# A change to a kernel

A Trainium2 kernel in Tile. Each change is traced through the code before it is run; then its result is given, and at the end why.

## The inputs

From the reference program:

~~~python
D_MODEL = 1024
BATCH = 1
SEQ = 512
DEPTH = 1
PLE_DIM = 256
MLA_HEADS = 8
QK_NOPE_DIM = 64
QK_ROPE_DIM = 32
V_HEAD_DIM = 64
Q_LORA_RANK = 384
KV_LORA_RANK = 256
ROPE_THETA = 10000.0
Q_BLOCK = 128
CONV_CHANNELS = 512
CONV_WIDTH = 31
MLA_WIDTH = MLA_HEADS * V_HEAD_DIM
D_MIX = MLA_WIDTH + CONV_CHANNELS
IN_PROJ_DIM = Q_LORA_RANK + KV_LORA_RANK + QK_ROPE_DIM + 2 * CONV_CHANNELS
D_FF = 2816
FFN_CONV_WIDTH = 3
NORM_EPS = 1e-6
DEPTH_2 = 2
N_A_LAYERS = DEPTH_2 // 2
N_B_LAYERS = DEPTH_2 - N_A_LAYERS
N_HEADS = 16
HEAD_DIM = 64
N_KV_GROUPS = 4
HEADS_PER_GROUP = N_HEADS // N_KV_GROUPS
D_FF_2 = 4 * D_MODEL
CONV_WIDTH_2 = 3
CMP_BLOCK = 32
CMP_STRIDE = 16
SEL_BLOCK = 64
SEL_TOP_N = 16
WINDOW = 512
PHI_HIDDEN = 256
N_BUCKETS = 32
MAX_DISTANCE = 128
EPS = 1e-6
NEG_INF = -1e30
FORCED_SCORE = 1e9
_drawn_inputs = setup_inputs
def setup_inputs(seed=0):
    out = dict(first_inputs(seed))
    for name, value in second_inputs(seed + 1).items():
        if name != "x":
            out[name + "_2"] = value
    return out
def setup_inputs(seed=0):
    import zlib
    import numpy as np
    out = dict(_drawn_inputs(seed))
    spreads = {}
    factors = {'g_q_a': 4.992,
     'g_kv_a': 3.269,
     'conv_b': 8.456,
     'conv_ln_b': 18.153,
     'ffn_dw_b': 8.0,
     'g_ple': 2.901,
     'kv_norm_2': 4.213,
     'cmp_pe_k_2': 8.0,
     'cmp_pe_v_2': 4.277,
     'conv_ln_g': 2.925}
    for name, (base, spread) in spreads.items():
        noise = np.random.default_rng([zlib.crc32(name.encode()), seed]).standard_normal(out[name].shape)
        drawn = base * np.exp(spread * noise) if base else spread * noise
        out[name] = __import__('jax').numpy.asarray(drawn.astype(out[name].dtype))
    for name, factor in factors.items():
        out[name] = (out[name] * factor).astype(out[name].dtype)
    return out
~~~

## The kernel

This version passes the check below. Parts that the changes do not touch are left out, as marked.

~~~python
import math
import numpy as np
import concourse.bass as bass
from concourse import mybir
FT = mybir.dt.float32
FR = mybir.dt.float32r
I32 = mybir.dt.int32
OP = mybir.AluOpType
AF = mybir.ActivationFunctionType
PSUM = bass.MemoryType.PSUM
T = 512
D = 1024
KT = D // 128
MH = 8
NH = 16
DFF1 = 2816
FT1 = DFF1 // 128
DFF2 = 4096
EPS = 1e-6
BIG = 1.0e30
CW = 31
ALL = slice(0, T)
HALVES = (slice(0, T // 2), slice(T // 2, T))
CHUNKS = ((0, 3), (3, 5), (5, 7), (7, 8))
_NEXT = [[("q", 0), ("q", 1)], [("k",)], [("v",)], []]
def _with_out(c):
    return [*_NEXT[:2], _NEXT[2] + [("p", c, 0, 4)], _NEXT[3] + [("p", c, 4, 8)]]
TASKS = [*_NEXT, *_with_out(0), *_with_out(1), [], [], [("p", 2, 0, 2)], [("p", 2, 2, 8)]]
PLACE = (2, 0, 0, 0) * 3 + (0, 0, 0, 0)
SPREAD = (0, 0, 8, 16, 24, 30, 30, 30, 30)
_COLS = [("g_mix_pre", 8), ("g_q_a", 3), ("g_kv_a", 2), ("conv_w", 4 * CW), ("conv_b", 4),
# ... lines 32 to 41 left out
NCOL = _n
def _vec(v):
    return np.asarray(v).reshape(-1, 128).T
def _units(w):
    w = np.asarray(w)
    k, m = w.shape
    return np.ascontiguousarray(
        w.reshape(k // 128, 128, m // 128, 128).transpose(2, 1, 0, 3).reshape(m // 128, 128, k))
def _unit(w):
    w = np.asarray(w)
    k, m = w.shape
    return np.ascontiguousarray(w.reshape(k // 128, 128, m).transpose(1, 0, 2).reshape(128, -1))
def _blocks(w):
    w = np.asarray(w)
    m = w.shape[1]
    a = w.reshape(4, 2, 128, m // 256, 2, 128).transpose(3, 4, 1, 2, 0, 5).reshape(m // 256, 2, 2, 128, 512)
    b = [a[:, i, j] for i, j in ((0, 0), (0, 1), (1, 1), (0, 0), (1, 0), (1, 0), (1, 1))]
    return np.ascontiguousarray(np.concatenate(b, 2))
def _buckets():
    dist = np.arange(T, dtype=np.int32)
    logd = np.log(np.maximum(dist, 1).astype(np.float32) / np.float32(16))
    large = 16 + (logd / np.float32(math.log(128 / 16)) * np.float32(16)).astype(np.int32)
    return np.where(dist < 16, dist, np.minimum(large, 31))
def _rope_consts():
    inv = np.float32(10000.0) ** (-np.arange(0, 32, 2, dtype=np.float32) / np.float32(32))
    r = np.zeros((128, 3), np.float32)
    for d in range(32):
        r[d] = (inv[d % 16], math.pi / 2, 1.0)
        r[32 + d] = (inv[d % 16], 0.0, -1.0 if d < 16 else 1.0)
    return r
def _pack(I):
    f = np.float32
    A = {}
# ... lines 75 to 78 left out
    rep = np.zeros((64, 128), f)
# ... lines 80 to 177 left out
def _body(tc, A, out):
    nc = tc.nc
    V, S, P, G = nc.vector, nc.scalar, nc.tensor, nc.gpsimd
    gp = tc.alloc_tile_pool(name="gp", bufs=1, reuse_waits="tile")
    wp = tc.alloc_tile_pool(name="wp", bufs=2, reuse_waits="tile")
    sp = tc.alloc_tile_pool(name="sp", bufs=2, reuse_waits="tile")
# ... lines 184 to 186 left out
    def psum_phase(name, **n):
        if ps[0] is not None:
            ps[0].release()
        ps[0] = tc.alloc_tile_pool(name=name, bufs=1, space=PSUM, reuse_waits="tile") if n else None
        banks.clear()
        banks.update(n)
    def pool(name, bufs=1, right=False):
        return tc.alloc_tile_pool(name=name, bufs=bufs, reuse_waits="tile",
                                  side="right" if right else "left")
    def temp_phase(name, right=True, at=None, **n):
        tp[:] = [at or pool(name, right=right), n]
    def scratch(tag):
        return tp[0].tile([128, T], FT, name=tag, bufs=tp[1][tag])
    def bank(tag):
        return ps[0].tile([128, T], FT, name=tag, bufs=banks[tag])
    x = [gp.tile([128, T], FT, name=f"x{k}") for k in range(KT)]
    cols = gp.tile([128, NCOL], FT, name="cols")
    nc.sync.dma_start(cols[:, :8], A["cols"][:, :8])
    nc.sync.dma_start(x[0], A["x"][0])
    ones = gp.tile([128, 1], FT, name="ones")
    V.memset(ones, 1.0)
    mhalf = gp.tile([128, 4], FT, name="mhalf")
    V.memset(mhalf, -0.5)
    warm = gp.tile([128, 4], FT, name="warm")
    S.activation(warm, mhalf, AF.Square)
    def col(name, i):
        c = _COL0[name] + i
        return cols[:, c:c + 1]
    def unit(src, gain=None, eng=V, pl=None, size=1024, bufs=(2, 2), dst=None, chunks=1):
        n = src.shape[-1]
        pl = pl or wp
        raw = pl.tile([128, size], FT, name="raw", bufs=bufs[0])[:, :n]
        for i in range(chunks):
            a = slice(i * n // chunks, (i + 1) * n // chunks)
            nc.sync.dma_start(raw[:, a], src[:, a])
        if gain is not None:
            r3 = raw.rearrange("p (k c) -> p k c", k=KT)
            c0 = _COL0[gain]
            G.tensor_tensor(r3, r3, cols[:, c0:c0 + KT, None].to_broadcast([128, KT, n // KT]), op=OP.mult)
        hi, lo = dst or (pl.tile([128, size], FR, name=w, bufs=bufs[1])[:, :n] for w in ("whi", "wlo"))
        for i in range(chunks):
            a = slice(i * n // chunks, (i + 1) * n // chunks)
            S.copy(hi[:, a], raw[:, a])
            eng.tensor_tensor(lo[:, a], raw[:, a], hi[:, a], op=OP.subtract)
        return hi, lo
    def split(src, h, l, scale=None, eng=None):
        if scale is None:
            S.copy(h, src)
            (eng or V).tensor_tensor(l, src, h, op=OP.subtract)
        else:
            S.activation(h, src, AF.Copy, scale=scale)
            V.scalar_tensor_tensor(l, src, scale, h, op0=OP.mult, op1=OP.subtract)
        return h, l
    def split_in(pl, tag, src, scale=None, bufs=None, eng=None):
        h = pl.tile([128, T], FR, name=tag + "h", bufs=bufs)
        l = pl.tile([128, T], FR, name=tag + "l", bufs=bufs)
        return split(src, h, l, scale, eng)
    def mm(acc, u, acts, m=128, c0=0, cols_=128, first=True, last=True, ts=None):
        hi, lo = u
        n = len(acts)
        if ts is not None:
            acc, acts = acc[:, ts], [(h[:, ts], l[:, ts]) for h, l in acts]
        for k, (h, l) in enumerate(acts):
            s = slice(k * cols_ + c0, k * cols_ + c0 + m)
            P.matmul(acc, hi[:, s], h, start=first and k == 0, stop=False)
            P.matmul(acc, hi[:, s], l, start=False, stop=False)
            P.matmul(acc, lo[:, s], h, start=False, stop=last and k == n - 1)
    def gemms(us, acts):
        accs = [bank("mm") for _ in us]
        return accs, [lambda a=a, u=u, ts=ts: mm(a, u, acts, ts=ts) for ts in HALVES for a, u in zip(accs, us)]
    def gemm(src, acts, u=None, tag="mm"):
        acc = bank(tag)
        mm(acc, u or unit(src), acts)
        return acc
    B11, B12, B21, B22, T1, T3, T2, T4 = range(8)
    def pair_sums(k, gain, pl, tpl):
        b, s = [pl.tile([128, 1024], FT, name=f"y{p}").rearrange("p (a t) -> p a t", a=4) for p in "hl"]
        for i in range(2):
            S.activation(b[:, 2 * i:2 * i + 2], x[k + i].rearrange("p (a t) -> p a t", a=2), AF.Copy,
                         scale=col(gain, k + i))
        V.tensor_tensor(s[:, 0], b[:, B11], b[:, B12], op=OP.subtract)
        V.tensor_tensor(s[:, 1], b[:, B22], b[:, B12], op=OP.subtract)
        V.scalar_tensor_tensor(s[:, 2], s[:, 0], -1.0, b[:, B22], op0=OP.mult, op1=OP.subtract)
        V.scalar_tensor_tensor(s[:, 3], s[:, 2], -1.0, b[:, B21], op0=OP.mult, op1=OP.subtract)
        return split(s, *(tpl.tile([128, 4, T // 2], FR, name=f"xt{k}{p}") for p in "hl"))
    def slots(tiles, sums):
        return [[p[:, ts] for p in t] for t in tiles for ts in HALVES] + [[p[:, i] for p in sums] for i in range(4)]
    def pair_units(src, pl):
        a, s = [wp.tile([128, 1024], FT, name="raw", bufs=2) for _ in range(2)]
        z = pl.tile([128, 512], FT, name="zraw")
        nc.sync.dma_start(s, src[:, 1024:2048])
        nc.gpsimd.dma_start(s, src[:, 2048:3072], accum_op=OP.add)
        nc.sync.dma_start(a, src[:, :1024])
        nc.sync.dma_start(z, src[:, 3072:])
        ua, us = [split(r, *(wp.tile([128, 1024], FR, name=w, bufs=2) for w in ("whi", "wlo"))) for r in (a, s)]
        uz = split(z, *(pl.tile([128, 512], FR, name=f"z{p}") for p in "hl"))
        uy = [pl.tile([128, 1024], FR, name=f"y{p}") for p in "hl"]
        a = a[:, 512:]
        V.tensor_tensor(z, s[:, 512:], z, op=OP.add)
        split(z, *(p[:, :512] for p in uy))
        V.tensor_tensor(a, z, a, op=OP.add)
        split(a, *(p[:, 512:] for p in uy))
        return ua, us, uy, uz
    def fast_pair(us, xps, pl, fill):
        ua, us_, uy, uz = us
        H = T // 2
        y1 = bank("y1")[:, :H]
        y4 = bank("mm")[:, :H]
        y2 = bank("mm")[:, :H]
        def prod(acc, u, c0, slot, first):
            hi, lo = u
            for j, xp in enumerate(xps):
                h, l = xp[slot]
                s = slice(c0 + 128 * j, c0 + 128 * j + 128)
                P.matmul(acc, hi[:, s], h, start=first and j == 0, stop=False, skip_group_check=True)
                P.matmul(acc, hi[:, s], l, start=False, stop=False, skip_group_check=True)
                P.matmul(acc, lo[:, s], h, start=False, stop=j == 3, skip_group_check=True)
        def copy(acc):
            t = pl.tile([128, H], FT, name="yc", bufs=4)
            S.copy(t, acc)
            return t
        prod(y1, ua, 0, B11, True)
        p1 = copy(y1)
        prod(y4, us_, 0, T1, True)
        p5 = copy(y4)
        prod(y2, ua, 512, B21, True)
        t1 = tmp()
        V.tensor_tensor(t1[:, :H], y2, p1, op=OP.add)
        prod(y1, uy, 0, T2, False)
        u2 = copy(y1)
        prod(y4, uy, 512, B22, False)
        V.tensor_tensor(t1[:, H:], y4, u2, op=OP.add)
        yield t1
        fill()
        prod(y1, us_, 512, T3, False)
        t2 = tmp()
        V.tensor_tensor(t2[:, H:], y1, p5, op=OP.add)
        fill()
        prod(y1, uz, 0, T4, False)
        S.copy(t2[:, :H], y1)
        yield t2
        fill()
        fill()
    class SumSq:
        def __init__(self, n, fast=False, whole=False):
            self.n, self.k, self.sum, self.last, self.fast = n, [0, 0], None, [None, None], fast
            self.whole = whole
        def add(self, src, ts=ALL):
            hs = [i for i in range(2) if ts in (ALL, HALVES[i])]
            k = self.k[hs[0]]
            if k == 0:
                self.sum = self.sum or scratch("ssq")
                S.activation(self.sum[:, ts], src[:, ts], AF.Square)
            else:
                s = scratch("sq")
                S.activation(s[:, ts], src[:, ts], AF.Square)
                if k < self.n - 1 or self.whole:
                    a = self.sum[:, ts]
                    (V if k >= self.n - 2 or self.fast else G).tensor_tensor(a, a, s[:, ts], op=OP.add)
                else:
                    for i in hs:
                        self.last[i] = s
            for i in hs:
                self.k[i] += 1
        def rstd(self, scale=None, ts=ALL):
            p = bank("t")
            b0, n = ts.start // 128, (ts.stop - ts.start) // 128
            for i in range(n):
                b = b0 + i
                tiles = [self.sum] if self.whole else [self.sum, self.last[b // 2]]
                for j, a in enumerate(tiles):
                    P.matmul(p[:, i:i + 1], a[:, b * 128:(b + 1) * 128], ones, start=j == 0, stop=a is tiles[-1])
            mv = sp.tile([128, 4], FT, name="mv")[:, :n]
            if scale is None:
                V.tensor_scalar(mv, p[:, :n], 1.0 / (128 * self.n), EPS, op0=OP.mult, op1=OP.add)
            else:
                scale = scale[:, b0:b0 + n]
                V.scalar_tensor_tensor(mv, p[:, :n], 1.0 / (128 * self.n), scale, op0=OP.mult, op1=OP.mult)
                V.tensor_tensor(mv, mv, scale, op=OP.mult)
                V.tensor_scalar(mv, mv, EPS, None, op0=OP.add)
            y = sp.tile([128, 4], FT, name="y")[:, :n]
            G.tensor_tensor(y, mv, mhalf[:, :n], op=OP.pow)
            a = sp.tile([128, 4], FT, name="a")[:, :n]
            V.tensor_tensor(a, mv, y, op=OP.mult)
            V.tensor_tensor(a, a, y, op=OP.mult)
            V.tensor_scalar(a, a, -0.5, 1.5, op0=OP.mult, op1=OP.add)
            r = sp.tile([128, 4], FT, name="r", bufs=4)[:, :n]
            V.tensor_tensor(r, y, a, op=OP.mult)
            if scale is not None:
                V.tensor_tensor(r, r, scale, op=OP.mult)
            return r
    def rows(c, p=None, ts=ALL):
        p = p or bank("t")
        for i in range((ts.stop - ts.start) // 128):
            a = ts.start + i * 128
            P.transpose(p[:, a:a + 128], c[:, i:i + 1].to_broadcast([128, 128]), ident)
        return p
    def row_tile(c, square=False):
        r = sp.tile([128, T], FT, name="R", bufs=2)
        S.activation(r, rows(c), AF.Square if square else AF.Copy)
        return r
    def rms(tiles, square=False):
        s = SumSq(len(tiles), whole=True)
        for t in tiles:
            s.add(t)
        c = s.rstd()
        return c, row_tile(c, square)
    def tmp():
        return scratch("tmp")
    def softmax(pl, passes, tab, gate, bufs):
        nm = pl.tile([128, 4], FT, name="nm", bufs=bufs)
        rs = pl.tile([128, 4], FT, name="rs", bufs=bufs)
        c = pl.tile([128, 4], FT, name="cf", bufs=bufs)
        w = [None] * 4
        pw = pl.tile([128, 1280], FT, name="pw", bufs=bufs)
# ... lines 402 to 423 left out
    def weigh(pl, w, vst, o, first, last):
        segs = ((0,), (1,), (2, 3)) if first else ((2, 3), (1,), (0,))
        for js in segs:
# ... lines 427 to 434 left out
            h = pl.tile([128, T], FR, name="pth", bufs=3)
            l = pl.tile([128, T], FR, name="ptl", bufs=3)
# ... lines 437 to 442 left out
    def fold(pl, o, dst, par, ts=ALL, copy=S.copy):
        t = pl.tile([128, T], FT, name="fold", bufs=1)
        a, b = (slice(0, 64), slice(64, 128)) if par == 0 else (slice(64, 128), slice(0, 64))
        copy(t[a, ts], o[b, ts])
        V.tensor_tensor(dst[a, ts], o[a, ts], t[a, ts], op=OP.add)
    def post_norm(src, F, gain, xg, scale=None, ts=ALL):
        for k in range(KT):
            t = tmp()[:, ts]
            V.scalar_tensor_tensor(t, src[k][:, ts], col(gain, k), F[:, ts], op0=OP.mult, op1=OP.mult)
            xk = x[k][:, ts]
            (V if k < 4 else G).tensor_tensor(xk, xk, t, op=OP.add)
            split(xk, xg[k][0][:, ts], xg[k][1][:, ts], scale and col(scale, k))
    def parts(pl, n, bufs=None):
        return [[pl.tile([128, T], FR, name=(f"xg{p}" if bufs else f"xg{k}{p}"), bufs=bufs) for p in "hl"]
                for k in range(n)]
    psum_phase("ps0", mm=6, t=2)
    mx = pool("mx")
    qa = [[mx.tile([128, T], FR, name=f"qa{c}{p}") for p in "hl"] for c in range(3)]
    kva = [[mx.tile([128, T], FR, name=f"kva{c}{p}") for p in "hl"] for c in range(2)]
    temp_phase("tp1", right=False, tmp=3, ssq=2, sq=3)
    cp = [mx.tile([128, CW - 1 + T], FT, name=f"cp{c}") for c in range(4)]
    rope = [mx.tile([128, T], FT, name=f"rope{par}") for par in range(2)]
    G.memset(rope[0][:64], 1.0)
    G.memset(rope[1][64:], 1.0)
    for c in range(4):
        G.memset(cp[c][:, :CW - 1], 0.0)
    xgp = pool("xg1", right=True)
    first = [unit(A["w_in"][0], chunks=2)]
    xg = []
    s1 = SumSq(KT, fast=True)
    for k in range(KT):
        if k > 0:
# ... lines 475 to 477 left out
        if k == 2:
            first.append(unit(A["w_in"][1]))
        h, l = (xgp.tile([128, T], FR, name=f"xg{k}{p}") for p in "hl")
        begin = S.activation(h, x[k], AF.Copy, scale=col("g_mix_pre", k))
        V.scalar_tensor_tensor(l, x[k], col("g_mix_pre", k), h, op0=OP.mult, op1=OP.subtract)
        xg.append((h, l))
    with tc.issue_after(begin.ins):
        for k in range(KT):
            s1.add(x[k])
    ident = gp.tile([128, 128], FT, name="ident")
    nc.sync.dma_start(ident, A["ident"])
    r1 = s1.rstd()
    R1 = row_tile(r1)
    mask = gp.tile([128, T], FT, name="mask")
    nc.sync.dma_start(mask, A["mask"])
    conv_y = [None] * 4
    def conv_taps(c, ks=range(CW - 1)):
        with tc.high_priority(offset=-5000):
            for k in ks:
                w = col("conv_w", c * CW + k)
                if c % 2 == 0:
                    t = mx.tile([128, T], FT, name="tap", bufs=2)
                    S.activation(t, cp[c][:, k:k + T], AF.Copy, scale=w)
                    G.tensor_tensor(conv_y[c], conv_y[c], t, op=OP.add)
                else:
                    V.scalar_tensor_tensor(conv_y[c], cp[c][:, k:k + T], w, conv_y[c], op0=OP.mult, op1=OP.add)
    def conv_in(c):
        pg = gemm(A["w_in"][2 * c], xg, first.pop(0) if first else None)
        pa = gemm(A["w_in"][2 * c + 1], xg, first.pop(0) if first else None)
        gt = tmp()
        V.tensor_tensor(gt, pg, R1, op=OP.mult)
        S.activation(gt, gt, AF.Sigmoid)
        V.tensor_tensor(gt, gt, R1, op=OP.mult)
        V.tensor_tensor(cp[c][:, CW - 1:], pa, gt, op=OP.mult)
        conv_y[c] = mx.tile([128, T], FT, name=f"cy{c}")
        S.activation(conv_y[c], cp[c][:, CW - 1:], AF.Identity, bias=col("conv_b", c),
                     scale=col("conv_w", c * CW + CW - 1))
# ... lines 515 to 518 left out
    posi = xgp.tile([64, T], I32, name="posi")
    nc.sync.dma_start(posi, bass.AP(tensor=A["pos"].tensor, offset=A["pos"].offset, ap=[[0, 64], [1, T]]))
    posf = xgp.tile([64, T], FT, name="posf")
    V.tensor_copy(posf, posi)
    rep = gp.tile([64, 128], FT, name="rep")
    nc.sync.dma_start(rep, A["rep"])
    MAGIC = 12582912.0
    C1 = 6.28125
# ... lines 527 to 529 left out
    n = xgp.tile([64, T], FT, name="rn")
# ... lines 531 to 537 left out
    V.tensor_scalar(tb, tb, ph, None, op0=OP.add)
    V.tensor_scalar(tb, tb, 3.1415925, -3.1415925, op0=OP.min, op1=OP.max)
    S.activation(tb, tb, AF.Sin)
    V.tensor_scalar(tb, tb, sg, None, op0=OP.mult)
    S.copy(rope[0][64:], tb)
    sk = SumSq(2)
    for c in range(2):
        acc = gemm(A["w_in"][8 + c], xg)
        sk.add(acc)
        split(acc, *kva[c], col("g_kv_a", c))
    ukr = unit(A["w_kr"])
    acc = bank("mm")
    mm(acc[:64], ukr, xg, m=64, cols_=64)
    kt_ = xgp.tile([64, T], FT, name="kr")
    V.tensor_tensor(kt_, acc[:64], rope[1][:64], op=OP.mult)
    V.tensor_tensor(kt_, kt_, R1[:64], op=OP.mult)
    prep = bank("mm")
    P.matmul(prep, rep, kt_, start=True, stop=True)
    krr = split_in(mx, "krr", prep)
    sq_ = SumSq(3)
    for c in range(3):
        acc = gemm(A["w_in"][10 + c], xg)
        sq_.add(acc)
        split(acc, *qa[c], col("g_q_a", c))
    ck = sk.rstd(r1)
    Fk = row_tile(ck)
    cq = sq_.rstd(r1)
    Fq = row_tile(cq)
    for par in range(2):
        V.scalar_tensor_tensor(rope[par], rope[par], -rope_sc, Fq, op0=OP.mult, op1=OP.mult)
# ... lines 568 to 570 left out
    psum_phase("ps1", mm=3, s=2, t=2, o=1)
    at = pool("at1", right=True)
    ukb = unit(A["w_kb"], dst=[at.tile([128, 1024], FR, name=f"ukb{p}") for p in "hl"])
    uvb = unit(A["w_vb"])
    vt = at.tile([128, 4, MH // 2, 192], FT, name="vt")
    G.memset(vt[:, :, :, 64:128], 0.0)
    for i in range(4):
        acc = bank("mm")
# ... lines 579 to 587 left out
    def weigh1(w, vst, o, par):
        for js in ((0,), (1,), (2, 3)):
# ... lines 590 to 592 left out
            for j in js:
                seg.append((j, n))
                for i in range(j, 4):
                    P.transpose(t[:, n:n + 128], w[i][:, 128 * j:128 * j + 128], ident)
                    n += 128
            p = at.tile([128, T], FT, name="pt", bufs=3)
            S.copy(p[:, :n], t[:, :n])
            for j, a in seg:
                P.matmul(o[:, 128 * j:], vst(j), p[:, a:a + 128 * (4 - j)], start=par == 0 and j == 0,
                         stop=par == 1 and j == 3)
    cs = []
    def conv_norm(part):
        if part == 0:
# ... lines 606 to 610 left out
            for i in range(4):
                P.matmul(p[:, i:i + 1], s12[:, i * 128:(i + 1) * 128], ones, start=True, stop=True)
            mu = sp.tile([128, 4], FT, name="mu")
            V.tensor_scalar(mu, p[:, :4], 1.0 / 512, None, op0=OP.mult)
            MU = tmp()
# ... lines 616 to 619 left out
        else:
            RL = tmp()
            S.copy(RL, rows(ss.rstd()))
            for c in range(4):
                V.tensor_tensor(conv_y[c], conv_y[c], RL, op=OP.mult)
                S.activation(conv_y[c], conv_y[c], AF.Silu, scale=col("conv_ln_g", c), bias=col("conv_ln_b", c))
                h = mx.tile([128, T], FR, name=f"cs{c}")
                l = mx.tile([128, CW - 1 + T], FR, name=f"cp{c}")
                cs.append(split(conv_y[c], h, l[:, :T]))
    ss = SumSq(4, whole=True)
    o1 = []
    accs = {}
    def start_out(m):
        with tc.high_priority(offset=-300):
            accs[m] = bank("mm")
            mm(accs[m], unit(A["w_o"][m][:, :384]), o1[:3], last=False)
    for hp in range(MH // 2):
        acc = bank("mm")
        mm(acc, ukb, kva, c0=128 * hp, cols_=512)
        ka = {}
        kf = at.tile([128, T], FT, name="kf", bufs=1)
        V.tensor_tensor(kf, acc, Fk, op=OP.mult)
        for par in range(2):
            a = slice(0, 64) if par == 0 else slice(64, 128)
            b = slice(64, 128) if par == 0 else slice(0, 64)
            kh = at.tile([128, T], FR, name="kh", bufs=4)
            kl = at.tile([128, T], FR, name="kl", bufs=4)
            split(kf[a], kh[a], kl[a], eng=G if hp else V)
            nc.sync.dma_start(kh[b].bitcast(FT), krr[0][b].bitcast(FT))
            nc.sync.dma_start(kl[b].bitcast(FT), krr[1][b].bitcast(FT))
            ka[par] = (kh, kl)
        o = bank("o")
        for par in range(2):
# ... lines 653 to 658 left out
            qf = at.tile([128, T], FT, name="qf", bufs=1)
            begin = V.tensor_tensor(qf, acc, tq[par], op=OP.mult)
            qh = at.tile([128, T], FR, name="qh", bufs=2)
            ql = at.tile([128, T], FR, name="ql", bufs=2)
# ... lines 663 to 676 left out
        accs[m] = bank("s")
# ... lines 678 to 680 left out
    e = [ep.tile([128, T], FT, name=f"e{k}") for k in range(KT)]
# ... lines 682 to 684 left out
    mix = [cv.tile([128, T], FT, name=f"mix{m}") for m in range(KT)]
    sm = SumSq(8)
    def mixed(m, acc, ts=ALL):
        S.copy(mix[m][:, ts], acc[:, ts])
        sm.add(mix[m], ts)
# ... lines 690 to 692 left out
    def halves_of(u):
        return [[w[:, 512 * i:512 * i + 512] for w in u] for i in range(2)]
# ... lines 695 to 698 left out
        accs[m] = bank(tag)
    F = []
    for ts, ms in zip(HALVES, ((4, 5, 6, 7), (6, 7, 4, 5))):
# ... lines 702 to 709 left out
    for k in range(2):
        t = cv.tile([128, T], FT, name="pin", bufs=2)
# ... lines 712 to 714 left out
    def embed(ms, pl):
        for m in ms:
            u = [pl.tile([128, 256], FR, name=f"up{p}", bufs=2) for p in "hl"]
            S.copy(e[m], gemm(None, pt, unit(A["w_ple_proj"][m], dst=u)))
    u0 = [unit(A[w][0]) for w in ("w_gate", "w_up")]
# ... lines 720 to 724 left out
    xg = parts(xgp, KT, 9)
# ... lines 726 to 728 left out
    u1 = [unit(A[w][1], dst=[up.tile([128, 1024], FR, name=f"{w}{p}") for p in "hl"], eng=G)
          for w in ("w_gate", "w_up")]
    acc0, steps = gemms(u0 + u1[:1], xg)
    F = rows(r, None, HALVES[1])
# ... lines 733 to 736 left out
    ahead = [acc0[:2], acc0[2:]]
# ... lines 738 to 740 left out
    dn = [ff.tile([128, T], FT, name=f"dn{k}") for k in range(KT)]
    def gate_up(f):
        return [gemm(A[w][f], xg) for w in ("w_gate", "w_up")]
    r2, R2 = rms(x)
    sd = SumSq(8)
    for ch in range(3):
        hid = []
        for f in range(8 * ch, min(8 * ch + 8, FT1)):
            pg, pu = ahead.pop(0) if f < 2 else gate_up(f)
            gpad = ff.tile([128, 2 + T], FT, name="gpad", bufs=2)
# ... lines 751 to 758 left out
            V.tensor_tensor(y, pu, y, op=OP.mult)
            hid.append(split_in(ff, "hid", y, bufs=10))
        for m in range(KT if ch < 2 else 3):
            acc = gemm(A[f"w_down{ch}"][m], hid)
            if ch == 0:
                S.copy(dn[m], acc)
# ... lines 765 to 769 left out
    for m in range(3, 8):
        dst = [ff.tile([128, 768], FR, name=f"ud{m}{p}") for p in "hl"] if m < 6 else None
        ud[m] = unit(A["w_down2"][m], dst=dst)
    acc = {m: bank("mm") for m in ud}
    F = []
    for ts, ms in zip(HALVES, (range(3, 8), (6, 7, *range(3, 6)))):
        for m in ms:
            mm(acc[m], ud[m], hid, ts=ts)
            V.tensor_tensor(dn[m][:, ts], acc[m][:, ts], dn[m][:, ts], op=OP.add)
            sd.add(dn[m], ts)
        r = sd.rstd(r2, ts)
        if ts is HALVES[0]:
            F.append(rows(r, None, ts))
    u0 = [unit(A["w_ple_gate"][m]) for m in range(2)]
    u1 = []
    embed(range(4, 8), ff)
    for m in range(2, 4):
        u1.append([unit(A["w_ple_gate"][m][:, 512 * i:512 * i + 512],
                        dst=[ff.tile([128, T], FR, name="hid" + p, bufs=10) for p in "hl"]) for i in range(2)])
    xg = parts(xgp, KT, 9)
    post_norm(dn, F[0], "g_ffn_post", xg, None, HALVES[0])
    ahead = [bank("mm") for _ in u0 + u1]
    def half(a, u, ts):
        if isinstance(u, list):
            mm(a, u[0], xg[:4], last=False, ts=ts)
            mm(a, u[1], xg[4:], first=False, ts=ts)
        else:
            mm(a, u, xg, ts=ts)
    F = rows(r, None, HALVES[1])
    post_norm(dn, F, "g_ffn_post", xg, None, HALVES[1])
    for ts in HALVES:
        for a, u in zip(ahead, u0 + u1):
            half(a, u, ts)
    for m in range(KT):
        se.add(e[m])
    RE = row_tile(se.rstd())
    ff.release()
    def gated(k, acc, e=e):
        t = tmp()
        S.activation(t, acc, AF.Sigmoid)
        V.scalar_tensor_tensor(e[k], e[k], col("g_ple", k), RE, op0=OP.mult, op1=OP.mult)
        V.tensor_tensor(t, t, e[k], op=OP.mult)
        V.tensor_tensor(x[k], x[k], t, op=OP.add)
    sx = SumSq(8, whole=True)
    for m in range(KT):
        gated(m, ahead.pop(0) if ahead else gemm(A["w_ple_gate"][m], xg))
        sx.add(x[m])
    r4 = sx.rstd()
    tp[0].release()
    ep.release()
    temp_phase("tp4", tmp=4, ssq=2, sq=3)
    md = pool("md", right=True)
    xg = parts(xgp, KT, 9)
    for k in range(KT):
        split(x[k], *xg[k], col("norm_mix0", k))
    R4 = row_tile(r4)
    R4s = row_tile(r4, square=True)
    hid = []
    for c in range(KT):
        pc = gemm(A["a_in"][8 + c], xg)
        pu = gemm(A["a_in"][16 + c], xg)
        pb = gemm(A["a_in"][c], xg)
        t = tmp()
        V.tensor_tensor(t, pc, R4s, op=OP.mult)
        gpad = md.tile([128, 2 + T], FT, name="gpad", bufs=2)
# ... lines 835 to 841 left out
        V.tensor_tensor(y, pb, y, op=OP.mult)
        hid.append(split_in(md, "hid", y, bufs=9))
    sx = SumSq(8, whole=True)
    for m in range(KT):
        acc = gemm(A["a_out"][m], hid)
        t = tmp()
        V.tensor_tensor(t, acc, R4, op=OP.mult)
        V.tensor_tensor(x[m], x[m], t, op=OP.add)
        sx.add(x[m])
    def mlp(l, md, xg, r, full, finished, ready=None, ahead=()):
        R = row_tile(r)
        sx = SumSq(8)
        sw = pool(f"sw{l}")
        tpl = pool(f"xt{l}")
        hids = [[None] * 4 for _ in range(8)]
        def hidden_tile(f, acc, op):
            t = tmp()
            V.scalar_tensor_tensor(t, acc, 0.0, R, op0=op, op1=OP.mult)
            S.activation(t, t, AF.Square)
            hids[f // 4][f % 4] = split_in(md, "hid", t, bufs=9)
        def unit2(c, m):
            return unit(A[f"mlp2_{l}_{c}"][m], pl=sw, size=512, bufs=(2, 3))
        def second(c, m):
            acc = gemm(None, hids[c], unit2(c, m))
            V.tensor_tensor(x[m], acc, x[m], op=OP.add)
        xps = [slots(xg[k:k + 2], pair_sums(k, f"norm_mlp{l}", sw, tpl)) for k in range(0, KT, 2)]
        for f in range(4):
            hidden_tile(f, ahead.pop(0) if ahead else gemm(A[f"mlp1_{l}"][f], xg), OP.max)
        for c in range(1, 8):
            fill = [(c - 1, m) for m in range(KT)]
            for p in range(2):
                us = pair_units(A[f"mlp1f_{l}"][2 * c + p], sw)
                for i, t in enumerate(fast_pair(us, xps, md, lambda: second(*fill.pop(0)))):
                    hidden_tile(4 * c + 2 * p + i, t, OP.min if i else OP.max)
        for m in range(full):
            second(7, m)
            if ready:
                ready(m, ALL)
            sx.add(x[m])
        ms = range(full, KT)
        us = {m: unit2(7, m) if m < KT - 1 else unit(A[f"mlp2_{l}_7"][m]) for m in ms}
        accs = {m: bank("mm") for m in ms}
        for ts, order in zip(HALVES, ([*ms], [*ms[-2:], *ms[:-2]])):
            for m in order:
                mm(accs[m], us[m], hids[7], ts=ts)
                V.tensor_tensor(x[m][:, ts], accs[m][:, ts], x[m][:, ts], op=OP.add)
                if ready:
                    ready(m, ts)
                sx.add(x[m], ts)
            finished(sx.rstd(ts=ts), ts)
        tpl.release()
        sw.release()
    xgp.release()
    xgp = pool("xg5")
    xg = parts(xgp, KT)
# ... lines 897 to 899 left out
    R5 = sp.tile([128, T], FT, name="R", bufs=2)
    def shared(m, ts):
        if m == len(xs):
            xs.append([xgp.tile([128, T], FR, name=f"xg{m}{p}") for p in "hl"])
        split(x[m][:, ts], *(p[:, ts] for p in xs[m]))
    def shared_norm(c, ts):
        S.copy(R5[:, ts], rows(c, None, ts)[:, ts])
    r5 = sx.rstd()
    psum_phase("ps2m", y1=2, mm=4, t=2)
    mlp(0, md, xg, r5, 4, shared_norm, shared)
    md.release()
    tp[0].release()
    b2 = pool("b2")
    at = pool("at2")
    def keys(g):
        acc = bank("mm")
        mm(acc, unit(A["w_k"][g], "kv_norm"), xs)
        f = at.tile([128, T], FT, name="pf", bufs=2)
        V.tensor_tensor(f, acc, R5, op=OP.mult)
        kk = []
        h, l = split_in(at, "st", f, bufs=1, eng=G)
        for b in range(2):
            kh = at.tile([128, T], FR, name="kh", bufs=4)
            kl = at.tile([128, T], FR, name="kl", bufs=4)
            for half in range(2):
                nc.sync.dma_start(kh[64 * half:64 * half + 64].bitcast(FT), h[64 * b:64 * b + 64].bitcast(FT))
                nc.sync.dma_start(kl[64 * half:64 * half + 64].bitcast(FT), l[64 * b:64 * b + 64].bitcast(FT))
            kk.append((kh, kl))
        return kk
    def values(g):
        acc = bank("mm")
        mm(acc, unit(A["w_v"][g], "kv_norm"), xs)
        f = at.tile([128, T], FT, name="pf", bufs=2)
        V.tensor_tensor(f, acc, R5, op=OP.mult)
        t = bank("t")
        for i in range(4):
            P.transpose(t[:, 128 * i:128 * i + 128], f[:, 128 * i:128 * i + 128], ident)
        v = at.tile([128, 4, 2, 128], FR, name="vt", bufs=2)
        split(t.rearrange("p (i b d) -> p i b d", i=4, b=2), v[:, :, :, :64], v[:, :, :, 64:])
        return v
    def queries(g, hp):
        acc = bank("mm")
        mm(acc, unit(A["w_q"][2 * g + hp], "norm_mix1"), xs)
        f = at.tile([128, T], FT, name="pf", bufs=2)
        V.scalar_tensor_tensor(f, acc, -0.125, R5, op0=OP.mult, op1=OP.mult)
        h, l = split_in(at, "st", f, bufs=1, eng=G)
        qs = []
        for par in range(2):
            a = slice(64 * par, 64 * par + 64)
            q = at.tile([128, T], FR, name="q", bufs=6)
            nc.sync.dma_start(q[:64].bitcast(FT), h[a].bitcast(FT))
            nc.sync.dma_start(q[64:].bitcast(FT), l[a].bitcast(FT))
            qs.append(q)
        return qs
    kc = [b2.tile([128, 608], FR, name=f"kc{i}") for i in range(2)]
    for t in kc:
        G.memset(t.bitcast(FT), 0.0)
    vz = b2.tile([128, 4, 4, 128], FR, name="vz")
    G.memset(vz.rearrange("p g a b -> p (g a b)").bitcast(FT), 0.0)
    gcol = b2.tile([128, 4, 48], FT, name="gcol")
    anyc = b2.tile([128, 16], FT, name="anyc")
    nc.scalar.dma_start(anyc, A["anyc"])
    maskc = b2.tile([128, T], FT, name="maskc")
    nc.scalar.dma_start(maskc, A["maskc"])
    cl = pool("cl", right=True)
    cm = pool("cm", right=True)
    def raw(s, accs):
        fh = cm.tile([128, 16, 4, 32], FR, name="fh" + s)
        fl = cm.tile([128, 16, 4, 32], FR, name="fl" + s)
# ... lines 969 to 973 left out
        for gp2 in range(2):
            acc = accs()
            r = cm.tile([128, T], FT, name="kvraw")
            V.tensor_tensor(r, acc, R5, op=OP.mult)
            for gg in range(2):
                g = 2 * gp2 + gg
                src = r[64 * gg:64 * gg + 64]
                for par in range(2):
                    for hf in range(2):
                        v = src[:, 16 * hf:16 * hf + 496].rearrange(
                            "p (n k two) -> p k n two", n=31, k=8)[:, :, :, par]
                        dh = fh[64 * par:64 * par + 64, 8 * hf:8 * hf + 8, g, :31]
# ... lines 986 to 989 left out
    def hidden(s, fh, fl, fill):
        acc = bank("s")
        for c in range(8):
            if fill and c % 2 == 0:
                fill.pop(0)()
            u = unit(A[f"phi_{s}1"][c], pl=cm, size=512, bufs=(4, 3))
            for k in range(2):
                h, l = [f[:, 2 * c + k].rearrange("p a b -> p (a b)") for f in (fh, fl)]
                w = slice(256 * k, 256 * k + 256)
                P.matmul(acc[:, :256], h, u[0][:, w], start=c == 0 and k == 0, stop=False)
                P.matmul(acc[:, :256], h, u[1][:, w], start=False, stop=False)
                P.matmul(acc[:, :256], l, u[0][:, w], start=False, stop=c == 7 and k == 1)
        f = cl.tile([128, 256], FT, name="hf")
        S.copy(f, acc[:, :256])
# ... lines 1004 to 1007 left out
        hh = cl.tile([128, 2, 128 * rep_], FR, name="hh" + s)
        hl = cl.tile([128, 2, 128 * rep_], FR, name="hl" + s)
        for m in range(2):
            b = cl.tile([128, 1], FT, name="peb", bufs=2)
            V.tensor_copy(b, t[:, 128 * m + 31:128 * m + 32])
            y = cl.tile([128, 128], FT, name="hy", bufs=2)
# ... lines 1014 to 1020 left out
    def gates():
        u = unit(A["w_g"], "norm_mix1")
        acc = bank("mm")
        mm(acc[:48], u, xs, m=48, cols_=48)
        f = at.tile([128, T], FT, name="pf", bufs=2)[:48]
        V.tensor_tensor(f, acc[:48], R5[:48], op=OP.mult)
        S.activation(f, f, AF.Sigmoid)
        p = bank("t")
        for i in range(4):
            P.transpose(p[:, 48 * i:48 * i + 48], f[:, 128 * i:128 * i + 128], ident[:48, :48])
        V.tensor_copy(gcol.rearrange("p a b -> p (a b)"), p[:, :192])
    ur = [unit(A["w_raw"][i], "kv_norm") for i in range(2)]
    ahead, steps = gemms(ur, xs)
# ... lines 1034 to 1044 left out
    acc = bank("mm")
# ... lines 1046 to 1050 left out
    acc = bank("mm")
# ... lines 1052 to 1064 left out
    cl.release()
    al = pool("al", right=True)
    aw = pool("aw", right=True)
    temp_phase("", at=al, ssq=1, sq=2)
    def compressed(g):
        tb = aw.tile([128, T], FT, name="tc", bufs=1)
        nc.sync.dma_start(tb, A["biasc"][g])
        V.tensor_tensor(tb, maskc, tb, op=OP.subtract)
        s = bank("s")
        for j in range(4):
            for e_ in range(2):
                a = 128 * g + 96 - 32 * j
                P.matmul(s, kc[e_][:, a:a + 128], qs[g][j], start=j + e_ == 0, stop=j + e_ == 4)
        V.tensor_tensor(tb, s, tb, op=OP.add)
        st = bank("t")
        for i in range(4):
            P.transpose(st[:, 128 * i:128 * i + 128], tb[:, 128 * i:128 * i + 128], ident)
        t3 = tb.rearrange("p (a n) -> p a n", n=32)
        s3 = st.rearrange("p (a n) -> p a n", n=32)
        nm = aw.tile([128, 16], FT, name="nmc", bufs=1)
        V.tensor_reduce(nm, s3, axis=mybir.AxisListType.X, op=OP.min)
        V.tensor_tensor(t3, s3, nm[:, :, None].to_broadcast([128, 16, 32]), op=OP.subtract)
        S.activation(tb, tb, AF.Exp, scale=-1.0)
        rs = nm
        V.tensor_reduce(rs, t3, axis=mybir.AxisListType.X, op=OP.add)
        V.reciprocal(rs, rs)
        V.tensor_tensor(rs, rs, anyc, op=OP.mult)
        gc = gcol[:, :, 12 * g:12 * g + 12].rearrange("p i (j b) -> p i j b", b=3)
        r4 = rs.rearrange("p (i j) -> p i j", i=4)
        V.tensor_tensor(r4, r4, gc[:, :, :, 0], op=OP.mult)
        V.tensor_tensor(t3, t3, rs[:, :, None].to_broadcast([128, 16, 32]), op=OP.mult)
        t = bank("t")
        for i in range(4):
            P.transpose(t[:, 128 * i:128 * i + 128], tb[:, 128 * i:128 * i + 128], ident)
        return split_in(aw, "pc", t, bufs=2)
    sx = SumSq(8)
    obs = []
    def project(c, m):
        acc = bank("mm")
        acts = obs[slice(*CHUNKS[c])]
        mm(acc, unit(A[f"b_o{c}"][m], eng=G), acts)
        V.tensor_tensor(x[m], acc, x[m], op=OP.add)
    def head(g, j, of):
        h = 4 * g + j
        tb = aw.tile([128, T], FT, name="tb", bufs=2)
        nc.sync.dma_start(tb, A["bias"][h])
        G.tensor_tensor(tb, mask, tb, op=OP.subtract)
        o = bank("o")
        place = PLACE[4 * g + j]
        def blocks(n):
            if n == place:
                for e_ in range(2):
                    P.matmul(o, vz[:, g, j, :], pcs[g][e_], start=n == 0 and e_ == 0, stop=n == 2 and e_ == 1)
        for b in range(2):
            blocks(b)
            k = kk[g][b]
            w = softmax(aw, ((qs[g][j], k[0]), (qs[g][j], k[1])), tb,
                        lambda i: gcol[:, i, 3 * h + 1 + b:3 * h + 2 + b], 3)
            weigh(aw, w, lambda jt: vt[g][:, jt, b, :], o, b == 0 and place > 0, b == 1 and place < 2)
        blocks(2)
        if h < NH - 1:
            fold(aw, o, of, j % 2)
        return o
    pcs[0] = compressed(0)
    for g in range(4):
        for j in range(4):
            if j % 2 == 0:
                of = aw.tile([128, T], FT, name="of", bufs=1)
            o = head(g, j, of)
            if j % 2 == 1:
                if g < 3 or j < 3:
                    obs.append(split_in(al, "ob", of, bufs=4, eng=G))
            with tc.high_priority(offset=-100):
                for f, *a in TASKS[4 * g + j]:
# ... lines 1139 to 1143 left out
                    else:
                        (kk if f == "k" else vt)[g + 1] = (keys if f == "k" else values)(g + 1)
            if g < 3 and j == 2:
                pcs[g + 1] = compressed(g + 1)
    psum_phase("ps4", y1=2, mm=4, t=2)
    last = unit(A["b_o_last"], eng=G)
    u0 = [unit(A["mlp1_1"][0], eng=G)]
    xg = parts(xgp, KT)
    obs.append([al.tile([128, T], FR, name=f"ob{p}", bufs=4) for p in "hl"])
    for ts in HALVES:
        fold(aw, o, of, 1, ts, copy=V.tensor_copy)
        h, l = (p[:, ts] for p in obs[-1])
        V.tensor_copy(h, of[:, ts])
        V.tensor_tensor(l, of[:, ts], h, op=OP.subtract)
    ahead = steps = None
    for ts in HALVES:
        for m in range(KT):
            acc = bank("t")
            mm(acc, last, obs[-1:], c0=128 * m, cols_=1024, ts=ts)
            xm = x[m][:, ts]
            V.tensor_tensor(xm, acc[:, ts], xm, op=OP.add)
            split(xm, *(p[:, ts] for p in xg[m]), col("norm_mlp1", m))
            sx.add(x[m], ts)
        if not ahead:
            ahead, steps = gemms(u0, xg)
        steps.pop(0)()
    r6 = sx.rstd()
    aw.release()
    al.release()
    at.release()
    b2.release()
    temp_phase("tp5", tmp=4, ssq=2, sq=3)
    md = pool("md5", right=True)
    def finish(c, ts):
        t = [md.tile([128, 2, T // 2], FT, name="hidh", bufs=9) for _ in range(4)]
        for k in range(KT):
            S.activation(t[k // 2][:, k % 2], x[k][:, ts], AF.Copy, scale=col("final_norm", k))
        RF = rows(c, None, ts)[:, ts]
        for k in range(KT):
            tk = t[k // 2]
            V.tensor_tensor(tk[:, k % 2], tk[:, k % 2], RF, op=OP.mult)
            if k % 2:
                (nc.scalar if k == 5 else nc.sync).dma_start(
                    out.rearrange("k p t -> p k t")[:, k - 1:k + 1, ts], tk)
    mlp(1, md, xg, r6, 4, finish, ahead=ahead)
    md.release()
    psum_phase("")
    tp[0].release()
    for p_ in (xgp, sp, wp, gp):
        p_.release()
def kernel(**inputs):
# ... lines 1195 to 1199 left out
    A = {n: nc.dram_tensor(n, a.shape, mybir.dt.from_np(a.dtype), kind="ExternalInput").ap()
         for n, a in arrays.items()}
    out = nc.dram_tensor("out_0_dram", (KT, 128, T), FT, kind="ExternalOutput").ap()
    with _tile.TileContext(nc, schedule_with_timeline_sim=True) as tc:
        _body(tc, A, out)
    r = _run(nc, [arrays], core_ids=[0])
# ... lines 1206 to 1208 left out
~~~

## The check

Each version is built for the chip and then run in the instruction-level simulator with its race detector on. The run must end, and the outputs must be finite and agree with the reference within bounds. A version can fail by a data race, a semaphore race, a deadlock, NaN or inf, wrong values, a read of memory that it has not written, or a refusal by the build. The simulator fills memory that was never written with NaN and refuses most reads of bytes that still belong to an earlier tile. Tile gives a tile its slot at its first write; tiles of one tag take their slots in the order in which the code first writes them, while other ready work may be reordered; a deadlock over slots is found when the kernel is built.

## Change 1, to the kernel above

~~~diff
--- before.py
+++ after.py
@@ -551,14 +551,14 @@
     kt_ = xgp.tile([64, T], FT, name="kr")
     V.tensor_tensor(kt_, acc[:64], rope[1][:64], op=OP.mult)
     V.tensor_tensor(kt_, kt_, R1[:64], op=OP.mult)
-    prep = bank("mm")
-    P.matmul(prep, rep, kt_, start=True, stop=True)
-    krr = split_in(mx, "krr", prep)
     sq_ = SumSq(3)
     for c in range(3):
         acc = gemm(A["w_in"][10 + c], xg)
         sq_.add(acc)
         split(acc, *qa[c], col("g_q_a", c))
+    prep = bank("mm")
+    P.matmul(prep, rep, kt_, start=True, stop=True)
+    krr = split_in(mx, "krr", prep)
     ck = sk.rstd(r1)
     Fk = row_tile(ck)
     cq = sq_.rstd(r1)
@@ -848,47 +848,69 @@
         V.tensor_tensor(t, acc, R4, op=OP.mult)
         V.tensor_tensor(x[m], x[m], t, op=OP.add)
         sx.add(x[m])
-    def mlp(l, md, xg, r, full, finished, ready=None, ahead=()):
-        R = row_tile(r)
-        sx = SumSq(8)
+    def mlp(l, md, xg, sx, full, finished, ready=None, ahead=()):
         sw = pool(f"sw{l}")
         tpl = pool(f"xt{l}")
         hids = [[None] * 4 for _ in range(8)]
-        def hidden_tile(f, acc, op):
+        def half_unit(src, dst=None):
+            return unit(src, pl=sw, size=512, bufs=(2, 3), dst=dst)
+        def first(f):
+            acc = bank("mm")
+            for i in range(2):
+                mm(acc, half_unit(A[f"mlp1_{l}"][f][:, 512 * i:512 * i + 512]), xg[4 * i:4 * i + 4],
+                   first=i == 0, last=i == 1)
+            return acc
+        def pair_weights(c, p):
+            return pair_units(A[f"mlp1f_{l}"][2 * c + p], sw)
+        accs = [ahead.pop(0) if ahead else first(f) for f in range(2)]
+        R = row_tile(sx.rstd())
+        def finished_tile(f, acc, op):
             t = tmp()
             V.scalar_tensor_tensor(t, acc, 0.0, R, op0=op, op1=OP.mult)
             S.activation(t, t, AF.Square)
             hids[f // 4][f % 4] = split_in(md, "hid", t, bufs=9)
-        def unit2(c, m):
-            return unit(A[f"mlp2_{l}_{c}"][m], pl=sw, size=512, bufs=(2, 3))
         def second(c, m):
-            acc = gemm(None, hids[c], unit2(c, m))
+            acc = bank("mm")
+            mm(acc, half_unit(A[f"mlp2_{l}_{c}"][m]), hids[c])
             V.tensor_tensor(x[m], acc, x[m], op=OP.add)
+        for f in range(2):
+            finished_tile(f, accs[f], OP.max)
         xps = [slots(xg[k:k + 2], pair_sums(k, f"norm_mlp{l}", sw, tpl)) for k in range(0, KT, 2)]
-        for f in range(4):
-            hidden_tile(f, ahead.pop(0) if ahead else gemm(A[f"mlp1_{l}"][f], xg), OP.max)
+        us = pair_weights(1, 0)
+        for f in range(2, 4):
+            finished_tile(f, first(f), OP.max)
         for c in range(1, 8):
-            fill = [(c - 1, m) for m in range(KT)]
+            fill = [(c - 1, m) for m in range(KT if c < 7 else full)]
             for p in range(2):
-                us = pair_units(A[f"mlp1f_{l}"][2 * c + p], sw)
-                for i, t in enumerate(fast_pair(us, xps, md, lambda: second(*fill.pop(0)))):
-                    hidden_tile(4 * c + 2 * p + i, t, OP.min if i else OP.max)
+                for i, t in enumerate(fast_pair(us or pair_weights(c, p), xps, md,
+                                                lambda: fill and second(*fill.pop(0)))):
+                    finished_tile(4 * c + 2 * p + i, t, OP.min if i else OP.max)
+                us = None
+        sx = SumSq(8)
         for m in range(full):
             second(7, m)
             if ready:
                 ready(m, ALL)
             sx.add(x[m])
         ms = range(full, KT)
-        us = {m: unit2(7, m) if m < KT - 1 else unit(A[f"mlp2_{l}_7"][m]) for m in ms}
+        us = {}
+        for m in ms:
+            dst = m > full and [wp.tile([128, 1024], FR, name=w, bufs=2) for w in ("whi", "wlo")]
+            us[m] = [half_unit(A[f"mlp2_{l}_{c}"][m], dst and [d[:, 512 * i:512 * i + 512] for d in dst])
+                     for i, c in enumerate((6, 7))]
         accs = {m: bank("mm") for m in ms}
+        r = []
         for ts, order in zip(HALVES, ([*ms], [*ms[-2:], *ms[:-2]])):
             for m in order:
-                mm(accs[m], us[m], hids[7], ts=ts)
+                for i, u in enumerate(us[m]):
+                    mm(accs[m], u, hids[6 + i], first=i == 0, last=i == 1, ts=ts)
                 V.tensor_tensor(x[m][:, ts], accs[m][:, ts], x[m][:, ts], op=OP.add)
                 if ready:
                     ready(m, ts)
                 sx.add(x[m], ts)
-            finished(sx.rstd(ts=ts), ts)
+            r.append(sx.rstd(ts=ts))
+        for i, ts in enumerate(HALVES):
+            finished(r[i], ts)
         tpl.release()
         sw.release()
     xgp.release()
@@ -904,9 +926,8 @@
         split(x[m][:, ts], *(p[:, ts] for p in xs[m]))
     def shared_norm(c, ts):
         S.copy(R5[:, ts], rows(c, None, ts)[:, ts])
-    r5 = sx.rstd()
     psum_phase("ps2m", y1=2, mm=4, t=2)
-    mlp(0, md, xg, r5, 4, shared_norm, shared)
+    mlp(0, md, xg, sx, 5, shared_norm, shared)
     md.release()
     tp[0].release()
     b2 = pool("b2")
@@ -1146,8 +1167,8 @@
             if g < 3 and j == 2:
                 pcs[g + 1] = compressed(g + 1)
     psum_phase("ps4", y1=2, mm=4, t=2)
-    last = unit(A["b_o_last"], eng=G)
-    u0 = [unit(A["mlp1_1"][0], eng=G)]
+    last = unit(A["b_o_last"], dst=[aw.tile([128, 1280], FR, name="pw", bufs=3)[:, :1024] for _ in range(2)])
+    u0 = [unit(A["mlp1_1"][m]) for m in range(2)]
     xg = parts(xgp, KT)
     obs.append([al.tile([128, T], FR, name=f"ob{p}", bufs=4) for p in "hl"])
     for ts in HALVES:
@@ -1167,7 +1188,7 @@
         if not ahead:
             ahead, steps = gemms(u0, xg)
         steps.pop(0)()
-    r6 = sx.rstd()
+        steps.pop(0)()
     aw.release()
     al.release()
     at.release()
@@ -1185,7 +1206,7 @@
             if k % 2:
                 (nc.scalar if k == 5 else nc.sync).dma_start(
                     out.rearrange("k p t -> p k t")[:, k - 1:k + 1, ts], tk)
-    mlp(1, md, xg, r6, 4, finish, ahead=ahead)
+    mlp(1, md, xg, sx, 5, finish, ahead=ahead)
     md.release()
     psum_phase("")
     tp[0].release()
~~~

### Trace

1. Hunks in order.
- H1: the `prep`/`krr` block moves after the `sq_` loop; PSUM tag `mm` in ps0 (6 banks), `kt_` in `xgp`, `krr` in `mx`.
- H2: `mlp` takes the `SumSq` object `sx` in place of `r`. New `first(f)` uses half units in `sw` (tags raw 2, whi/wlo 3, size 512). `rstd` moves inside. `pair_weights(1,0)` is issued early. `fill` is shortened for c=7. The tail uses chunks 6 and 7 per `m`, with `dst` in `wp` whi/wlo (2 slots). `finished` is deferred.
- H3: `r5 = sx.rstd()` is removed; `full` goes from 4 to 5.
- H4: `last` goes into two `pw` tiles of `aw`, now FR; `u0` holds two units in `wp`.
- H5: `r6` is removed; two `steps` run per half.
- H6: `mlp(1, ..., sx, 5, ...)`.

2. H1. The `mm` accumulators are each consumed by `add` and `split` right after their matmuls. `kt_` is in `xgp`, whose release is not among the printed lines before `ck`. `krr` is first read in the `hp` loop, well after the new write.

3. `sx` in `mlp(0)`. The parameter is read by `sx.rstd()` before `sx = SumSq(8)` rebinds it. The object is `SumSq(8, whole=True)`, with `sum` in tp4 tag ssq (2 slots). tp4 is released only after `mlp(0)`. The bank `t` now comes from ps2m (t=2). The new sum takes the second ssq slot. `md` hid has 9 slots, and the earlier hid tiles were consumed by the `a_out` loop.

4. `sx` in `mlp(1)`. Is it read after its pool is released?
- `temp_phase("", at=al, ssq=1, sq=2)` makes `al` the scratch pool.
- `sx = SumSq(8)` is filled in the `for ts in HALVES` loop, so `sx.sum` and `sx.last[0]`, `sx.last[1]` are tiles of `al`.
- The passing code runs `r6 = sx.rstd()` before `al.release()`.
- After the change the order is `aw.release()`, `al.release()`, `at.release()`, `b2.release()`, `temp_phase("tp5", ...)`, `md = pool("md5", right=True)`, then `mlp(1, md, xg, sx, ...)`.
- Inside, `R = row_tile(sx.rstd())` issues `P.matmul(p[:, i:i+1], a[:, b*128:(b+1)*128], ones, ...)` with `a` in `[self.sum, self.last[b // 2]]`. These are tiles of a pool already released.
- No line moves `al.release()` later, so this read follows the release in the order of the code.

5. What the stale read meets. `al` is a right-side pool. `tp5` and `md5` are right-side pools allocated next, so they take the space that `al` and `aw` gave up. Between the release and `rstd`, `mlp(1)` allocates `sw1` and `xt1` (left side) and pops the two `ahead` banks. It writes nothing to tp5 or md5 in program order before the `rstd` matmuls. The first writes there are `t = tmp()` in `finished_tile`, which read `R` and so depend on the `rstd` matmuls. Another md5 write (the `yc` of `copy(y1)` in `fast_pair`) does not depend on `R`: `copy(y1)` needs only `xps` and `us`. The release of `al` was recorded before those matmuls were traced, so the waits for reusing its bytes cannot include them. Two outcomes follow. The builder rejects an access to a tile of a released pool, or it accepts it and the read is unordered against later writers. The Trainium skill does not say which.

6. The early `pair_weights(1, 0)` and slots.
- `pair_units` takes both `wp` raw slots, both `wp` whi/wlo slots, and `sw` tags yh, yl, zraw, zh, zl (1 slot each).
- `pair_sums` also uses `sw` tags yh/yl. All four calls precede `pair_weights`, and each is consumed by its `split` into `tpl`.
- `first(2)` and `first(3)` use only `sw` raw/whi/wlo, so they do not wait on the held `wp` slots. Each half unit is consumed by its `mm` at once; 3 slots suffice.
- In `mlp(1)`, `u0` holds both `wp` whi/wlo slots until the four steps finish, and those precede `pair_weights`.

7. `gemms(u0, xg)` with two units gives 4 steps, ordered (H0,u0), (H0,u1), (H1,u0), (H1,u1). Two pops per half match `ts`. Each accumulator has its own bank. H0 finishes its group before the `start` of H1 clears the bank's written-bits. By the Trainium skill, page "PSUM — Partial Sum Buffer", that start clears bits and not data, so the H0 columns keep their values. `last` no longer uses `wp`, which frees the two slots that `u0` needs.

8. `pw` tiles. They are [128,1280] at 4 bytes per element, with `bufs=3` as in `softmax(aw, ..., 3)`. `hi` is written by `S.copy` and `lo` by V, both as FR, before `mm` reads 1024 columns (`c0=128*m`, one act). The reads precede `aw.release()`. The softmax lines are left out.

9. `fill`.
- c=1..6: 8 entries, 4 calls per `fast_pair`, 2 pairs, so all are consumed.
- c=7: 5 entries (6,0)..(6,4). p=0 pops 4, p=1 pops 1, and the remaining three calls short-circuit on the empty list.
- Chunk 6 for m=5,6,7 is added in the tail through `hids[6]`, so every chunk reaches every `m` once.
- hid slots: chunks 6 and 7 live together make 8 of 9. At c=7, `hids[5]` was consumed during c=6.

10. Tail slots.
- `second(7, 0..4)` consume their `sw` units at once.
- m=5: `dst` is False. `False and ...` passes False, and `dst or (...)` allocates 2 of the 3 `sw` whi/wlo slots.
- m=6 and m=7: one `wp` whi/wlo pair each, 2 of 2, written in column halves. The last pair units were consumed in c=7.
- `accs` takes 3 of 4 `mm` banks.
- Orders are [5,6,7] and [6,7,5]. Each half starts at i=0 and stops at i=1, with 4 acts of 128 columns per 512-wide unit.
- `shared` appends `xs` in order 0..7.

11. `SumSq(8)` counts. Five ALL adds bring k to 5 for both halves, then three per half give k=5,6,7. `last[0]` holds one sq slot of 3 and is read by `rstd(H0)` before H1 needs more than two. Tag `r` has 4 slots and two are held until `finished`. The `t` banks are consumed in turn. In `finish`, hidh (9 slots) holds 8 hid tiles, all released once the H1 matmuls end, which does not depend on `finished`.

12. Weighing. Slots, banks, indices and sums close in steps 2, 3 and 6 to 11. The one fault is step 4: `sx.rstd()` in `mlp(1)` reads `sx.sum` and `sx.last` after `al.release()`. The misordering is certain because it lies in program order as traced. The build meets it first, since pool lifetimes are fixed while tracing. A race or stale read on reused tp5/md5 bytes is possible only if the build accepts the access. The forecast is a refusal by the build, with a race as second choice.

Verdict before the run: the build refuses it (chance of passing: 10 in 100).

### Result

The version passed the check.

## Why change 1 passed

A near version deadlocked:

~~~text
DeadlockException: Deadlock detected!
Tile yh_7251 (needed by I-7253, InstActivation from kernel.py::265) is waiting for a slot of tag 'yh' (without tag= or offset=, a tile's tag is its name) of pool 'sw0' (bufs=1); all of that tag's slots are held by yh_7229.
Tile zraw_7802 (needed by I-7806, InstDMACopy from kernel.py::280) is waiting for a slot of tag 'zraw' (without tag= or offset=, a tile's tag is its name) of pool 'sw0' (bufs=1); all of that tag's slots are held by zraw_7582.
[cut]
~~~

From that version to this one:

~~~diff
--- before.py
+++ after.py
@@ -865,5 +865,4 @@
         accs = [ahead.pop(0) if ahead else first(f) for f in range(2)]
         R = row_tile(sx.rstd())
-        us = pair_weights(1, 0)
         def finished_tile(f, acc, op):
             t = tmp()
@@ -878,4 +877,5 @@
             finished_tile(f, accs[f], OP.max)
         xps = [slots(xg[k:k + 2], pair_sums(k, f"norm_mlp{l}", sw, tpl)) for k in range(0, KT, 2)]
+        us = pair_weights(1, 0)
         for f in range(2, 4):
             finished_tile(f, first(f), OP.max)
~~~

The tightest place is the early `us = pair_weights(1, 0)`. `pair_units` and `pair_sums` both name tiles `f"y{p}"` in `sw`, where each of these tags has one slot. The deciding rule: a tile holds its tag's slot from its first write until its last access ends, and tiles of one tag are first written in code order (the check's text).

In the passing version the four `pair_sums` calls come first. Each `b` (yh) is read by the vector operations and each `s` (yl) by `split`, none of which needs pair weights. `uy` then takes the slots and is read by `prod(y1, uy, 0, T2, False)` and `prod(y4, uy, 512, B22, False)`, whose `xps` already exist.

The near version called `pair_weights(1, 0)` before `xps`. So `uy` took yh first and could be freed only by `fast_pair`, which needs `xps`, which needs yh for `b`. The message fits this: yh_7251, needed by the activation I-7253 (line 265, the `S.activation` into `b`), waits on yh_7229 (`uy`, the first yh tile of `sw0` in that version). The wait of zraw_7802 on zraw_7582 is likely a consequence, since a later `z` is read by a `split` into yh.

The read of `sx` after `al.release()` was built and ran without a reported race or stale read. The simulator pass settles nothing about the chip (not run).

The trace in hindsight. Step 5 went wrong: "The release of `al` was recorded before those matmuls were traced, so the waits for reusing its bytes cannot include them." It assumed that a pool's release closes the list of readers, offered only refusal or race, and step 12 ranked refusal first on unknown builder behaviour. Step 4's ordering fact is correct for the order of the code, but it was no fault.

The passing kernel prints the same pattern: `psum_phase("ps4", ...)` runs `ps[0].release()`, and `fold(aw, o, of, 1, ts, ...)` afterwards reads `o`, a bank of that pool. That rules out a blanket refusal. The protection in both places is likely that reuse waits on the users of each tile's bytes; no run isolates this.

Step 5 also took the overlap of tp5 and md5 with `al` as given. Step 6 closed the yh order correctly, though `b` is freed by the vector operations, not by `split`. The counts in steps 7, 9, 10 and 11 recount correctly. Step 7 is wrong that `last` no longer uses `wp`: `unit` still takes its `raw` tile there, and only the whi/wlo slots are freed.

To carry over. When a call is hoisted so that its tiles are held for later use, list every tag it shares in a one-slot pool and check that the readers of the held tile need no tile of that tag written after it. When a read moves past a pool's `release()`, look for such a read in the passing kernel and at how the pools are allocated before forecasting a refusal.
